# A change to a kernel

A Trainium2 kernel in raw Bass. Each change is traced through the code before it is run; then its result is given, and at the end why.

## The inputs

From the reference program:

~~~python
D_MODEL = 1024
BATCH = 1
SEQ = 2048
DEPTH = 1
DEC_BATCH = 1
DEC_SEQ = 64
PAST_LEN = 512
CHUNK = 64
EPS = 1e-6
GLA_HEADS = 4
GLA_DK = 64
GLA_DV = 128
GLA_KW = GLA_HEADS * GLA_DK
GLA_VW = GLA_HEADS * GLA_DV
GLA_RANK = 16
GLA_TAU = 16.0
POOL_WINDOWS = (2, 4, 8, 16)
POOL_GROUPS = 4
POOL_GW = 128
POOL_W = POOL_GROUPS * POOL_GW
POOL_BUF = 15
GDN_HEADS = 4
GDN_DK = 128
GDN_DV = 128
GDN_KW = GDN_HEADS * GDN_DK
GDN_VW = GDN_HEADS * GDN_DV
CONV_W = 4
GDN_CONV_CH = 2 * GDN_KW + GDN_VW
N_BRANCH = 3
SPLIT_SIZES = (GLA_KW, GLA_KW, GLA_VW, GLA_RANK, GLA_VW,
               POOL_W, POOL_W,
               GDN_CONV_CH, GDN_HEADS, GDN_HEADS, GDN_VW,
               N_BRANCH * D_MODEL)
D_IN = sum(SPLIT_SIZES)
kernel_name = 'hybrid_gla_pool_gdn_stream_step'
_drawn_inputs = setup_inputs
def setup_inputs(seed: int = 0) -> dict:
    key = jax.random.key(seed)
    ks = jax.random.split(key, 24)
    f32 = jnp.float32
    def nrm(k, shape, scale):
        return jax.random.normal(k, shape, f32) * scale
    dt = jnp.exp(jax.random.uniform(ks[21], (DEPTH, GDN_HEADS), f32, math.log(1e-3), math.log(1e-1)))
    return {
        'x_prompt': nrm(ks[0], (BATCH, SEQ, D_MODEL), 1.0),
        'x_sample': nrm(ks[1], (DEC_BATCH, DEC_SEQ, D_MODEL), 1.0),
        'state_gla': nrm(ks[2], (DEPTH, DEC_BATCH, GLA_HEADS, GLA_DK, GLA_DV), 0.3),
        'state_gdn': nrm(ks[3], (DEPTH, DEC_BATCH, GDN_HEADS, GDN_DK, GDN_DV), 0.1),
        'cache_gdn_conv': nrm(ks[4], (DEPTH, DEC_BATCH, CONV_W - 1, GDN_CONV_CH), 1.0),
        'cache_pool': nrm(ks[5], (DEPTH, DEC_BATCH, POOL_BUF, POOL_W), 1.0),
        'norm_pre': 1.0 + nrm(ks[6], (DEPTH, D_MODEL), 0.05),
        'w_in': nrm(ks[7], (DEPTH, D_MODEL, D_IN), D_MODEL ** -0.5),
        'gla_wf2': nrm(ks[8], (DEPTH, GLA_RANK, GLA_KW), GLA_RANK ** -0.5),
        'gla_bf': nrm(ks[9], (DEPTH, GLA_KW), 0.1),
        'gla_norm': 1.0 + nrm(ks[10], (DEPTH, GLA_VW), 0.05),
        'gla_wo': nrm(ks[11], (DEPTH, GLA_VW, D_MODEL), GLA_VW ** -0.5),
        'pool_w': nrm(ks[12], (DEPTH, POOL_GROUPS, POOL_GW, POOL_GW), POOL_GW ** -0.5),
        'pool_scale': 1.0 + nrm(ks[13], (DEPTH, POOL_W), 0.1),
        'pool_wo': nrm(ks[14], (DEPTH, POOL_W, D_MODEL), POOL_W ** -0.5),
        'gdn_conv': nrm(ks[15], (DEPTH, CONV_W, GDN_CONV_CH), CONV_W ** -0.5),
        'gdn_a_log': jnp.log(jax.random.uniform(ks[16], (DEPTH, GDN_HEADS), f32, 1.0, 16.0)),
        'gdn_dt_bias': dt + jnp.log(-jnp.expm1(-dt)),
        'gdn_norm': 1.0 + nrm(ks[17], (DEPTH, GDN_VW), 0.05),
        'gdn_wo': nrm(ks[18], (DEPTH, GDN_VW, D_MODEL), GDN_VW ** -0.5),
        'w_out': nrm(ks[19], (DEPTH, D_MODEL, D_MODEL), D_MODEL ** -0.5),
        'norm_post': 1.0 + nrm(ks[20], (DEPTH, D_MODEL), 0.05),
    }
def setup_inputs(seed=0):
    import zlib
    import numpy as np
    out = dict(_drawn_inputs(seed))
    spreads = {}
    factors = {}
    for name, (base, spread) in spreads.items():
        noise = np.random.default_rng([zlib.crc32(name.encode()), seed]).standard_normal(out[name].shape)
        drawn = base * np.exp(spread * noise) if base else spread * noise
        out[name] = jnp.asarray(drawn.astype(out[name].dtype))
    for name, factor in factors.items():
        out[name] = (out[name] * factor).astype(out[name].dtype)
    return out
~~~

## The kernel

This version passes the check below. Parts that the changes do not touch are left out, as marked.

~~~python
from contextlib import ExitStack
import concourse.bass as bass
from concourse import mybir
F32 = mybir.dt.float32
F32R = mybir.dt.float32r
ALU = mybir.AluOpType
ACT = mybir.ActivationFunctionType
P = 128
DM = 1024
KD = DM // P
NP_ = 2048
NS_ = 64
NT = NP_ + NS_
TILES = 6
TW = NT // TILES
HEADS = 4
CHUNKS = NP_ // P
EPS = 1e-6
LEVELS = 7
ROW = 2144
POOL_HALO = 15
CONV_HALO = 3
# ... lines 23 to 26 left out
M_UPPER = 0
M_NEG = M_UPPER + P
M_POS = M_NEG + P
# ... lines 30 to 37 left out
F_CONV = F_POOL + 8
# ... lines 39 to 44 stand in the diff
A_COPY = 1
# ... lines 46 to 49 left out
R_LOGF = 8
# ... lines 51 to 54 left out
R_END = 31
# ... lines 56 to 65 left out
    def add(self, semaphore):
        self.semaphores.append(semaphore)
        return semaphore
# ... lines 69 to 81 left out
def norm_phase(nc, d, hi, lo, consts):
    tiles = CHUNKS + 1
    with ExitStack() as ctx, Held(nc) as held:
        def sb(name, shape, dt=F32):
            return ctx.enter_context(nc.sbuf_tensor(name, shape, dt))
        def sem(name):
            return held.add(nc.alloc_semaphore(name))
# ... lines 89 to 96 left out
        turned = ctx.enter_context(nc.psum_tensor("turned", [P, 2, KD, P], F32))
# ... lines 98 to 104 left out
        scaled_ready = sem("scaled_ready")
# ... lines 106 to 111 stand in the diff
                sp.dma_start(consts[:, :], d["consts"]).then_inc(gain_landed, 16)
                sp.dma_start(gain[:, :], d["norm_pre"].to_broadcast([P, DM])).then_inc(gain_landed, 16)
                sp.dma_start(x_in[:, 0], d["x_prompt"][0:P, :]).then_inc(x_landed[0], 16)
                sp.dma_start(x_in[:, 1], d["x_prompt"][P:2 * P, :]).then_inc(x_landed[1], 16)
                with sp.Fori(1, CHUNKS // 2) as i:
# ... lines 117 to 123 left out
            def _(act):
                def statistics(t, i, u):
                    act.wait_ge(x_landed[u], i * 16 + 16)
                    nc.scalar.activation(squares[:, :], x_in[:, u], ACT.Square,
                                         accum_out=sums[:, u:u + 1]).then_inc(sums_ready, 1)
                    act.wait_ge(sums_ready, t + 1)
                    nc.scalar.activation(logs[:, u:u + 1], sums[:, u:u + 1], ACT.Ln, bias=eps[:, 0:1],
                                         scale=1.0 / DM).then_inc(logs_ready, 1)
# ... lines 132 to 149 stand in the diff
                def scale(t, u):
# ... lines 151 to 161 stand in the diff
                scale(1, 1)
                low(0, 0)
# ... lines 164 to 177 stand in the diff
                    pe.wait_ge(scaled_ready, t + 1)
                    for k in range(KD):
                        mm = nc.tensor.transpose(turned[:, u, k], x_scaled[:, u, k * P:(k + 1) * P], ident)
                    mm.then_inc(turned_ready, 1)
# ... lines 182 to 184 left out
                with pe.Fori(1, CHUNKS // 2) as i:
                    for u in range(2):
                        pe.wait_ge(lo_ready, i * 2 + (u - 1))
# ... lines 188 to 194 stand in the diff
        def sem(name):
            return held.add(nc.alloc_semaphore(name))
        w_raw = sb("w_raw", [P, 2, DM])
        w_hi = sb("w_hi", [P, 2, KD, P], F32R)
        w_lo = sb("w_lo", [P, 2, KD, P], F32R)
        X = sb("row_x", [P, 2, ROW])
        Y = sb("row_y", [P, 2, ROW])
        T = sb("row_t", [P, ROW])
# ... lines 203 to 211 left out
        zero = sb("zero", [P, 1])
        zeros = zero[:, 0:1].rearrange("p (a b) -> p a b", b=1).to_broadcast([P, KD, P])
        ones = consts[:, C_ONES:C_ONES + P]
        zero_set = sem("zero_set")
# ... lines 216 to 219 left out
        dense_ready = sem("dense_ready")
# ... lines 221 to 244 left out
        norm_ready = sem("norm_ready")
# ... lines 246 to 251 stand in the diff
        with nc.Block() as block:
            @block.gpsimd
            def _(pool):
                def split(i, f, p):
                    pool.wait_ge(w_landed[p], i * 16 + 16)
                    raw = w_raw[:, p].rearrange("p (k m) -> p k m", k=KD)
                    nc.gpsimd.tensor_tensor(w_hi[:, p], raw, zeros, ALU.add).then_inc(w_high, 1)
# ... lines 259 to 272 left out
            def _(pe):
                def project(f, p, own, before):
                    pe.wait_ge(w_split, f + 1)
                    for t in range(TILES):
                        if t >= 2:
# ... lines 278 to 289 stand in the diff
                    return act_free, n
# ... lines 291 to 493 left out
            def _(dve):
# ... lines 495 to 646 left out
                conv_silu(8, 1, last=True)
                conv(9, 0, 4 * 16)
                conv_silu(9, 0, last=True)
                conv(10, 1, 5 * 16)
# ... lines 651 to 661 stand in the diff
                    sp.dma_start(w_raw[:, p], d["w_in"][bass.ds(f, 1)].rearrange("a p n -> p (a n)")) \
                        .then_inc(w_landed[p], 16)
                load(0, 0, 0)
# ... lines 665 to 683 left out
                def store(dst, row, ready, count, stored):
                    sp.wait_ge(ready, count)
                    sp.dma_start(dst, row).then_inc(stored, 16)
# ... lines 687 to 694 left out
                store(feat[:, R_LOGF], T[:, 0:NT], logf_ready, 1, special_stored)
                copied(1, 1)
                copied(1, 0)
                store(feat[:, R_LOGF + 1], T[:, 0:NT], logf_ready, 2, special_stored)
                store(feat[:, R_GB], X[:, 0, 0:NT], logf_ready, 2, special_stored)
# ... lines 700 to 705 stand in the diff
                        sp.wait_ge(dve_free, i * (2 * TILES) + (2 - p) * TILES)
                        sp.dma_start(feat[:, bass.ds(i * 2 + (R_GLA_Z + 1 - p), 1)]
# ... lines 708 to 730 left out
                with sp.Fori(0, EARLY_GATES // 2 - 2) as i:
                    for p in (1, 0):
                        load_next(i * 2 + (F_GATE + 3 - p), p)
                        sp.wait_ge(act_free, i * (2 * TILES) + (A_GATE + 2 - p) * TILES)
                        sp.dma_start(gates[:, bass.ds(i * 2 + (1 - p), 1)].rearrange("p a n -> p (a n)"),
                                     Y[:, p, 0:NT]).then_inc(gate_stored[p], 16)
                for n in range(EARLY_GATES - 4, EARLY_GATES):
# ... lines 738 to 746 stand in the diff
            return ctx.enter_context(nc.sbuf_tensor(name, shape, dt))
        def bank(name, shape=(P, HEADS, P)):
# ... lines 749 to 754 stand in the diff
        decay_beta = sb("decay_beta", [P, 2, HEADS])
        g_col = sb("g_col", [P, HEADS])
# ... lines 757 to 777 stand in the diff
        F = sb("F", [P, LEVELS + 2, 2, P])
        KF = sb("KF", [P, LEVELS + 1, 2, P])
        QF = sb("QF", [P, LEVELS + 1, 2, P])
        masked = sb("masked", [P, HEADS, LEVELS, HALF])
        gla_att = sb("gla_att", [P, HEADS, P])
        gla_v = sb("gla_v", [P, HEADS, P])
# ... lines 784 to 790 stand in the diff
        x_bank = bank("x_bank")
        pair_bank = bank("pair_bank", (P, 8, HALF))
        gate_bank = bank("gate_bank", (P, 2, 512))
        ring = [bank("ring0"), bank("ring1"), bank("ring2")]
        ident = consts[:, C_IDENT:C_IDENT + P]
# ... lines 796 to 812 left out
        S = {n: held.add(nc.alloc_semaphore(n)) for n in PE_ + DVE_ + ACT_ + POOL_}
        z_ready = held.add(nc.alloc_semaphore("z_ready"))
        z_taken = held.add(nc.alloc_semaphore("z_taken"))
        xt_products = held.add(nc.alloc_semaphore("xt_products"))
        xt_updated = held.add(nc.alloc_semaphore("xt_updated"))
        x_turned = held.add(nc.alloc_semaphore("x_turned"))
        x_taken = held.add(nc.alloc_semaphore("x_taken"))
# ... lines 820 to 825 stand in the diff
        gate_stored = [held.add(nc.alloc_semaphore(f"late_gate_stored{p}")) for p in range(2)]
        in_landed = [held.add(nc.alloc_semaphore(f"in_landed{p}")) for p in range(2)]
        masks_landed = held.add(nc.alloc_semaphore("masks_landed"))
        eps_ready = held.add(nc.alloc_semaphore("eps_ready"))
        state_landed = held.add(nc.alloc_semaphore("state_landed"))
        state_stored = held.add(nc.alloc_semaphore("state_stored"))
        state_zero = held.add(nc.alloc_semaphore("state_zero"))
        out_stored = held.add(nc.alloc_semaphore("out_stored"))
        outg_stored = held.add(nc.alloc_semaphore("outg_stored"))
        feat, outs, gates = d["feat"], d["branch_out"], d["gates"]
        def now(eng, name, c):
            eng.wait_ge(S[name], c + (2 if name in EARLY else 1))
        def before(eng, name, c):
            assert name in EARLY, name
            eng.wait_ge(S[name], c + 1)
# ... lines 841 to 844 left out
        def half_of(h):
            return slice(64 * (h % 2), 64 * (h % 2) + 64)
        def levels_of(n):
            return n.bit_length() - 1
        with nc.Block() as block:
            @block.sync
# ... lines 851 to 866 stand in the diff
                    now(sp, "out_ready", c)
                    sp.dma_start(outs[:, 8:12, bass.ds(c * P, n)], out_sb[0][:, :, 0:n]).then_inc(out_stored, 16)
                sp.sem_inc(out_stored, 16)
                sp.sem_inc(outg_stored, 16)
# ... lines 871 to 891 stand in the diff
                sp.dma_start(d["new_gdn_prompt"].rearrange("h d v -> d h v"), state[:, :, :]).then_inc(state_stored, 16)
# ... lines 893 to 910 left out
            def per_chunk(eng, chunk):
                with eng.Fori(0, CHUNKS // 2) as i:
                    chunk(i * 2, i, 0, P)
                    chunk(i * 2 + 1, i, 1, P)
                chunk(CHUNKS, CHUNKS // 2, 0, NS_)
            @block.tensor
            def _(pe):
                matmul, transpose = nc.tensor.matmul, nc.tensor.transpose
                def chunk(c, i, p, n):
                    I = inputs[:, p]
                    L = levels_of(n)
# ... lines 922 to 936 stand in the diff
                    pe.wait_ge(in_landed[p], i * 16 + 16)
                    before(pe, "SSQ_taken", c)
                    transpose(ring[0][0:n, 0], I[:, R_GB, 0:n], ident).then_inc(S["gbt"], 1)
                    before(pe, "SSQg_taken", c)
# ... lines 941 to 1056 left out
                                    start=False, stop=True)
                    mm.then_inc(S["Og"], 1)
# ... lines 1059 to 1065 stand in the diff
                    now(pe, "q_dec_ready", c)
                    now(pe, "U_taken", c)
                    for h in range(HEADS):
                        matmul(ring[0][:, h, 0:n], U[0:n, h], att[0:n, h, 0:n], start=True, stop=False)
# ... lines 1070 to 1090 left out
            def _(act):
# ... lines 1092 to 1151 left out
                act.sem_inc(gate_taken, 2)
                per_chunk(act, chunk)
# ... lines 1154 to 1173 stand in the diff
                    tt(k_dec[:, :, 0:n], I[:, R_GDN_K:R_GDN_K + 4, 0:n], e_row[:, :, 0:n],
                       ALU.mult).then_inc(S["k_dec_ready"], 1)
                    now(pool, "KK_taken", c)
                    tt(M0[0:n, :, 0:n], M[0:n, :, 0:n], over_heads(masks[0:n, M_LOW:M_LOW + n]),
                       ALU.mult).then_inc(S["M0_ready"], 1)
# ... lines 1179 to 1184 stand in the diff
                    for b in range(2):
                        last = tt(QF[:, :, b, 0:n], q[:, :, b].to_broadcast([P, LEVELS + 1, n]),
                                  F[:, 0:LEVELS + 1, b, 0:n], ALU.mult)
# ... lines 1188 to 1193 stand in the diff
                    for l in range(L):
                        s = 1 << l
                        own = second_halves(gla_att[0:n, :, 0:n], s)
                        ins = tt(own, own, halves_packed(masked[0:n, :, l, 0:n // 2], s), ALU.add)
                        if l < L - 1:
                            ins.then_inc(att_added, 1)
# ... lines 1200 to 1214 stand in the diff
                def chunk(c, i, p, n):
                    I = inputs[:, p]
                    L = levels_of(n)
                    def over_heads(x, m=HEADS):
                        return x.rearrange("p (a b) -> p a b", a=1).to_broadcast([n, m, n])
                    def per_token(x, w=P):
                        return x.rearrange("p (a b) -> p a b", b=1).to_broadcast([n, HEADS, w])
                    beta = decay_beta[0:n, 1]
                    dve.wait_ge(in_landed[p], i * 16 + 16)
                    for b in range(2):
                        last = nc.vector.tensor_tensor_scan(b_sum[:, b, 0:n], ones[:, 0:n], I[:, R_LOGF + b, 0:n],
# ... lines 1226 to 1255 left out
                    for h in range(HEADS):
                        last = stt(M[0:n, h, 0:n], ring[1][0:n, h, 0:n], beta[:, h:h + 1], dec_kk[0:n, h, 0:n],
# ... lines 1258 to 1264 left out
                    for b in range(2):
                        k = I[:, R_GLA_K + b:R_GLA_K + b + 1, 0:n].to_broadcast([P, LEVELS + 1, n])
                        last = tt(KF[:, :, b, 0:n], k, F[:, 1:LEVELS + 2, b, 0:n], ALU.mult)
                    last.then_inc(S["KF_ready"], 1)
                    now(dve, "m0t", c)
                    tt(XT[0:n, :, 0:n], over_heads(ident[0:n, 0:n]), ring[1][0:n, :, 0:n],
# ... lines 1271 to 1277 stand in the diff
                           level_masks[0:n, 0:L, 0:n // 2], ALU.mult).then_inc(pairs_masked, 1)
                    for l in range(1, L):
# ... lines 1280 to 1287 left out
                        if l == 1:
                            now(dve, "diag", c)
                            tt(gla_att[0:n, :, 0:n], ring[0][0:n, :, 0:n], over_heads(ident[0:n, 0:n]),
                               ALU.mult).then_inc(S["diag_taken"], 1)
# ... lines 1292 to 1294 left out
                        new = second_halves(XT[0:n, :, 0:n], s)
# ... lines 1296 to 1306 stand in the diff
                    now(dve, "dS", c)
                    for h in range(HEADS):
                        last = stt(state[:, h], state[:, h], e_row[:, h, n - 1:n], ring[1][:, h], ALU.mult, ALU.add)
                    last.then_inc(S["dS_taken"], 1)
                    now(dve, "dSg", c)
                    for h in range(HEADS):
                        rows = half_of(h)
                        last = stt(gla_state[rows, h], gla_state[rows, h], F[rows, 0, h // 2, n - 1:n],
# ... lines 1315 to 1324 left out
class LateWeights:
    FIRST = 4
    BYTES = 4
# ... lines 1328 to 1346 left out
def branch_phase(nc, d, late):
    K = 12
    TT = 256
    TILES_B = NP_ // TT
    with ExitStack() as ctx, Held(nc) as held:
        def sb(name, shape, dt=F32):
            return ctx.enter_context(nc.sbuf_tensor(name, shape, dt))
        def sem(name):
            return held.add(nc.alloc_semaphore(name))
# ... lines 1356 to 1363 left out
        part = sb("part", [P, 2, TT])
        merged = sb("merged", [P, 2, TT])
# ... lines 1366 to 1373 left out
        outs, gates = d["branch_out"], d["gates"]
        def load_o(sp, t, n=TT):
            sp.dma_start(o_raw[:, :, 0:n], outs[:, :, bass.ds(t * TT, n)]).then_inc(o_landed, 16)
        def load_gates(sp, t, half, n=TT):
# ... lines 1378 to 1407 left out
                def store(t, m, n=TT):
                    sp.wait_ge(merged_ready, t * KD + (m + 1))
                    sp.dma_start(d["merged"][:, m, bass.ds(t * TT, n)], merged[:, m % 2, 0:n]) \
                        .then_inc(merged_stored[m % 2], 16)
# ... lines 1412 to 1461 left out
                def low(t, p, n):
                    dve.wait_ge(o_high, t + 1)
                    nc.vector.tensor_tensor(o_lo[:, p, :, 0:n], o_raw[:, :, 0:n],
                                            o_hi[:, p, :, 0:n].bitcast(F32), ALU.subtract).then_inc(o_split, 1)
# ... lines 1466 to 1507 left out
def output_phase(nc, d, late):
    with ExitStack() as ctx, Held(nc) as held:
        def sb(name, shape, dt=F32):
            return ctx.enter_context(nc.sbuf_tensor(name, shape, dt))
        def sem(name):
            return held.add(nc.alloc_semaphore(name))
        w_hi = sb("wout_hi", [P, KD, DM], F32R)
        w_lo = sb("wout_lo", [P, KD, DM], F32R)
# ... lines 1516 to 1552 left out
                def load(t, p, n=P):
                    x = d["x_prompt"][bass.ds(t * P, P), :] if n == P else d["x_sample"]
                    sp.dma_start(m_raw[:, p, :, 0:n], d["merged"][:, :, bass.ds(t * P, n)]).then_inc(m_landed[p], 16)
                    sp.dma_start(x_in[0:n, p], x).then_inc(x_landed[p], 16)
                def store(t, p, n=P):
                    y_out = d["y_prompt"][bass.ds(t * P, P), :] if n == P else d["y_sample"]
                    sp.wait_ge(result_ready, t + 1)
                    sp.dma_start(y_out, result[0:n, p]).then_inc(stored[p], 16)
# ... lines 1561 to 1576 left out
                def high(t, i, p, n):
                    act.wait_ge(m_landed[p], i * 16 + 16)
                    if not (isinstance(t, int) and t < 2):
                        act.wait_ge(y_ready, t - 1)
                    nc.scalar.copy(m_hi[:, p, :, 0:n], m_raw[:, p, :, 0:n]).then_inc(m_high, 1)
                def statistics(t, p, n):
                    act.wait_ge(y_ready, t + 1)
                    if not (isinstance(t, int) and t < 2):
                        act.wait_ge(normed_ready, t - 1)
                    nc.scalar.activation(squares[0:n], y[0:n, p], ACT.Square,
                                         accum_out=stat[0:n, p, 0:1]).then_inc(sum_ready, 1)
                    act.wait_ge(sum_ready, t + 1)
                    nc.scalar.activation(stat[0:n, p, 1:2], stat[0:n, p, 0:1], ACT.Ln, bias=eps[0:n, 0:1],
                                         scale=1.0 / DM).then_inc(log_ready, 1)
                    act.wait_ge(log_ready, t + 1)
                    nc.scalar.activation(stat[0:n, p, 2:3], stat[0:n, p, 1:2], ACT.Exp,
                                         scale=-0.5).then_inc(rstd_ready, 1)
# ... lines 1594 to 1643 left out
                def low(t, p, n):
                    dve.wait_ge(m_high, t + 1)
                    nc.vector.tensor_tensor(m_lo[:, p, :, 0:n], m_raw[:, p, :, 0:n],
                                            m_hi[:, p, :, 0:n].bitcast(F32), ALU.subtract).then_inc(m_split, 1)
# ... lines 1648 to 1683 left out
def program(nc, d):
    with Held(nc) as held:
# ... lines 1686 to 1699 stand in the diff
def shape_constants():
    import numpy as np
    c = np.zeros((P, C_END), np.float32)
    m = np.zeros((P, M_END), np.float32)
# ... lines 1704 to 1711 left out
    for n in range(LEVELS):
        s = 1 << n
        low = (row // (2 * s) == col // (2 * s)) & (row // s % 2 == 1) & (col // s % 2 == 0)
# ... lines 1715 to 1724 left out
        part = w[:, cols:cols + P]
# ... lines 1726 to 1759 left out
_OUTS = {
    "y_prompt": (NP_, DM), "y_sample": (NS_, DM),
    "new_gla_prompt": (HEADS, 64, P), "new_gdn_prompt": (HEADS, P, P),
    "new_conv_prompt": (P, 12, CONV_HALO), "new_pool_prompt": (P, 4, POOL_HALO),
# ... lines 1764 to 1770 stand in the diff
    from concourse.bass_utils import run_bass_kernel_spmd
# ... lines 1772 to 1791 left out
~~~

## The check

Each version is built for the chip and then run in the instruction-level simulator with its race detector on. The run must end, and the outputs must be finite and agree with the reference within bounds. A version can fail by a data race, a semaphore race, a deadlock, NaN or inf, wrong values, a read of memory that it has not written, or a refusal by the build. The simulator fills memory that was never written with NaN and refuses most reads of bytes that still belong to an earlier tile.

## Change 1, to the kernel above

~~~diff
--- before.py
+++ after.py
@@ -39,6 +39,7 @@
 F_GATE = F_CONV + 12
 F_END = F_GATE + 24
 LATE_GATES = CHUNKS
+HALF_TOKENS = NT // 2
 EARLY_GATES = 24 - LATE_GATES
 F_LATE = F_GATE + EARLY_GATES
 A_SPECIAL = 0
@@ -106,6 +107,12 @@
         turned_ready = sem("turned_ready")
         hi_ready = sem("hi_ready")
         lo_ready = sem("lo_ready")
+        MIDDLE = HALF_TOKENS // P
+        CUT = HALF_TOKENS - MIDDLE * P
+        def pieces(t, n, where):
+            if where is None:
+                return ((0, slice(MIDDLE * P, HALF_TOKENS), slice(0, CUT)), (1, slice(0, P - CUT), slice(CUT, P)))
+            return ((where, bass.ds(t * P - where * HALF_TOKENS, n), slice(0, n)),)
         with nc.Block() as block:
             @block.sync
             def _(sp):
@@ -132,18 +139,28 @@
                     act.wait_ge(logs_ready, t + 1)
                     nc.scalar.activation(rstd[:, u:u + 1], logs[:, u:u + 1], ACT.Exp,
                                          scale=-0.5).then_inc(rstd_ready, 1)
-                def high(t, u, n=P):
+                def high(t, u, n=P, where=0):
                     act.wait_ge(turned_ready, t + 1)
-                    nc.scalar.copy(hi[:, :, bass.ds(t * P, n)], turned[:, u, :, 0:n]).then_inc(hi_ready, 1)
+                    for half, cols, own in pieces(t, n, where):
+                        last = nc.scalar.copy(hi[half][:, :, cols], turned[:, u, :, own])
+                    last.then_inc(hi_ready, 1)
+                def pair(i, where):
+                    statistics(i * 2 + 1, i, 1)
+                    high(i * 2, 0, where=where)
+                    statistics(i * 2 + 2, i + 1, 0)
+                    high(i * 2 + 1, 1, where=where)
                 use_log_exp_tables(nc)
                 act.wait_ge(eps_set, 1)
                 statistics(0, 0, 0)
-                with act.Fori(0, CHUNKS // 2) as i:
-                    statistics(i * 2 + 1, i, 1)
-                    high(i * 2, 0)
-                    statistics(i * 2 + 2, i + 1, 0)
-                    high(i * 2 + 1, 1)
-                high(CHUNKS, 0, NS_)
+                with act.Fori(0, MIDDLE // 2) as i:
+                    pair(i, 0)
+                statistics(MIDDLE + 1, MIDDLE // 2, 1)
+                high(MIDDLE, 0, where=None)
+                statistics(MIDDLE + 2, MIDDLE // 2 + 1, 0)
+                high(MIDDLE + 1, 1, where=1)
+                with act.Fori(MIDDLE // 2 + 1, CHUNKS // 2) as i:
+                    pair(i, 1)
+                high(CHUNKS, 0, NS_, 1)
             @block.vector
             def _(dve):
                 nc.vector.memset(eps[:, :], EPS).then_inc(eps_set, 1)
@@ -151,11 +168,19 @@
                     dve.wait_ge(rstd_ready, t + 1)
                     nc.vector.scalar_tensor_tensor(x_scaled[:, u], x_in[:, u], rstd[:, u:u + 1], gain[:, :],
                                                    ALU.mult, ALU.mult).then_inc(scaled_ready, 1)
-                def low(t, u, n=P):
+                def low(t, u, n=P, where=0):
                     dve.wait_ge(hi_ready, t + 1)
-                    nc.vector.tensor_tensor(lo[:, :, bass.ds(t * P, n)], turned[:, u, :, 0:n],
-                                            hi[:, :, bass.ds(t * P, n)].bitcast(F32),
-                                            ALU.subtract).then_inc(lo_ready, 1)
+                    for half, cols, own in pieces(t, n, where):
+                        last = nc.vector.tensor_tensor(lo[half][:, :, cols], turned[:, u, :, own],
+                                                       hi[half][:, :, cols].bitcast(F32), ALU.subtract)
+                    last.then_inc(lo_ready, 1)
+                def pair(i, where, second):
+                    dve.wait_ge(turned_ready, i * 2)
+                    scale(i * 2 + 1, 1)
+                    low(i * 2, 0, where=where)
+                    dve.wait_ge(turned_ready, i * 2 + 1)
+                    scale(i * 2 + 2, 0)
+                    low(i * 2 + 1, 1, where=second)
                 dve.wait_ge(gain_landed, 32)
                 scale(0, 0)
                 dve.wait_ge(rstd_ready, 2)
@@ -164,14 +189,12 @@
                 dve.wait_ge(turned_ready, 1)
                 scale(2, 0)
                 low(1, 1)
-                with dve.Fori(1, CHUNKS // 2) as i:
-                    dve.wait_ge(turned_ready, i * 2)
-                    scale(i * 2 + 1, 1)
-                    low(i * 2, 0)
-                    dve.wait_ge(turned_ready, i * 2 + 1)
-                    scale(i * 2 + 2, 0)
-                    low(i * 2 + 1, 1)
-                low(CHUNKS, 0, NS_)
+                with dve.Fori(1, MIDDLE // 2) as i:
+                    pair(i, 0, 0)
+                pair(MIDDLE // 2, None, 1)
+                with dve.Fori(MIDDLE // 2 + 1, CHUNKS // 2) as i:
+                    pair(i, 1, 1)
+                low(CHUNKS, 0, NS_, 1)
             @block.tensor
             def _(pe):
                 def turn(t, u):
@@ -188,7 +211,7 @@
                         turn(i * 2 + u, u)
                 pe.wait_ge(lo_ready, CHUNKS - 1)
                 turn(CHUNKS, 0)
-def project_phase(nc, d, hi, lo, h_all, consts):
+def project_phase(nc, d, hi, lo, consts):
     with ExitStack() as ctx, Held(nc) as held:
         def sb(name, shape, dt=F32):
             return ctx.enter_context(nc.sbuf_tensor(name, shape, dt))
@@ -246,6 +269,7 @@
         qkv_ready = sem("qkv_ready")
         qkv_stored = [sem("qkv_stored0"), sem("qkv_stored1")]
         caches_stored = sem("caches_stored")
+        h_saved = sem("h_saved")
         gate_stored = [sem("gate_stored0"), sem("gate_stored1")]
         feat, gates, outs = d["feat"], d["gates"], d["branch_out"]
         PARAMS = 12 * 16
@@ -278,12 +302,13 @@
                             pe.wait_ge(own[0], own[1] * TILES + (t - 1))
                         elif before is not None:
                             pe.wait_ge(before[0], before[1] * TILES + (TILES + t - 1))
+                        h_hi, h_lo = hi[t // 3], lo[t // 3]
                         for k in range(KD):
-                            cols = slice(t * TW, (t + 1) * TW)
+                            cols = slice(t % 3 * TW, (t % 3 + 1) * TW)
                             out = dense[:, t % 2, 0:TW]
-                            nc.tensor.matmul(out, w_hi[:, p, k], hi[:, k, cols], start=(k == 0), stop=False)
-                            nc.tensor.matmul(out, w_hi[:, p, k], lo[:, k, cols], start=False, stop=False)
-                            mm = nc.tensor.matmul(out, w_lo[:, p, k], hi[:, k, cols], start=False,
+                            nc.tensor.matmul(out, w_hi[:, p, k], h_hi[:, k, cols], start=(k == 0), stop=False)
+                            nc.tensor.matmul(out, w_hi[:, p, k], h_lo[:, k, cols], start=False, stop=False)
+                            mm = nc.tensor.matmul(out, w_lo[:, p, k], h_hi[:, k, cols], start=False,
                                                   stop=(k == KD - 1))
                         mm.then_inc(dense_ready, 1)
                 def by_act(n):
@@ -651,11 +676,6 @@
                 conv_silu(10, 1, last=True)
                 conv(11, 0, 5 * 16)
                 conv_silu(11, 0, last=True)
-                for t in range(TILES):
-                    dve.wait_ge(dense_ready, (F_LATE - 1) * TILES + t + 1)
-                    cols = slice(t * TW, (t + 1) * TW)
-                    nc.vector.tensor_tensor(h_all[:, :, cols], hi[:, :, cols].bitcast(F32),
-                                            lo[:, :, cols].bitcast(F32), ALU.add)
             @block.sync
             def _(sp):
                 def load(i, f, p):
@@ -700,6 +720,8 @@
                 with sp.Fori(2, 4) as i:
                     for p in (1, 0):
                         copied(i, p)
+                sp.dma_start(d["h_second"][:, 0], hi[1][:, :, :].bitcast(F32)).then_inc(h_saved, 16)
+                sp.dma_start(d["h_second"][:, 1], lo[1][:, :, :].bitcast(F32)).then_inc(h_saved, 16)
                 with sp.Fori(0, 4) as i:
                     for p in (1, 0):
                         load_next(i * 2 + (F_SILU + 1 - p), p)
@@ -738,9 +760,10 @@
                     p = 1 - n % 2
                     store(gates[:, n], Y[:, p, 0:NT], act_free, (A_GATE + n + 1) * TILES, gate_stored[p])
                 sp.wait_ge(caches_stored, 4 * 16)
+                sp.wait_ge(h_saved, 2 * 16)
                 for p in range(2):
                     sp.wait_ge(gate_stored[p], EARLY_GATES // 2 * 16)
-def chunk_phase(nc, d, consts, h_all, late):
+def chunk_phase(nc, d, consts, h_hi, h_lo, late):
     TURNS = LEVELS - 2
     with ExitStack() as ctx, Held(nc) as held:
         def sb(name, shape, dt=F32):
@@ -749,6 +772,9 @@
             return ctx.enter_context(nc.psum_tensor(name, list(shape), F32))
         masks = sb("masks", [P, M_END])
         gate_w = sb("gate_w", [P, 2, KD, P])
+        gate_w_hi = sb("gate_w_hi", [P, 2, KD, P], F32R)
+        gate_w_lo = sb("gate_w_lo", [P, 2, KD, P], F32R)
+        zero = sb("chunk_zero", [P, 1])
         gate_row = sb("gate_row", [P, 2, TW])
         eps = sb("chunk_eps", [P, 1])
         inputs = sb("inputs", [P, 2, R_END, P])
@@ -757,21 +783,18 @@
         g_row = sb("g_row", [P, HEADS, P])
         e_row = sb("e_row", [P, HEADS, P])
         d_col = sb("d_col", [P, HEADS])
-        diff = sb("diff", [P, HEADS, P])
         dec_kk = sb("dec_kk", [P, HEADS, P])
         dec_qk = sb("dec_qk", [P, HEADS, P])
         M = sb("M", [P, HEADS, P])
         M0 = sb("M0", [P, HEADS, P])
         X = sb("X", [P, HEADS, P])
         XT = sb("XT", [P, HEADS, P])
-        XTb = sb("XTb", [P, HEADS, P])
         Z = sb("Z", [P, HEADS, HALF])
         att = sb("att", [P, HEADS, P])
         k_dec = sb("k_dec", [P, HEADS, P])
         q_dec = sb("q_dec", [P, HEADS, P])
         k_tok = sb("k_tok", [P, HEADS, P])
         v_tok = sb("v_tok", [P, HEADS, P])
-        rhs = sb("rhs", [P, HEADS, P])
         U = sb("U", [P, HEADS, P])
         state = sb("state", [P, HEADS, P])
         b_sum = sb("b_sum", [P, 2, P])
@@ -784,7 +807,6 @@
         gla_k = sb("gla_k", [P, 2, P])
         gla_state = sb("gla_state", [P, HEADS, P])
         sq = [sb("sq_gdn", [P, HEADS, P]), sb("sq_gla", [P, HEADS, P])]
-        oz = [sb("oz_gdn", [P, HEADS, P]), sb("oz_gla", [P, HEADS, P])]
         out_sb = [sb("out_gdn", [P, HEADS, P]), sb("out_gla", [P, HEADS, P])]
         level_bank = bank("level_bank", (P, 2, HEADS, HALF))
         z_bank, xt_bank = level_bank[:, 0], level_bank[:, 1]
@@ -820,6 +842,11 @@
         pairs_ready = held.add(nc.alloc_semaphore("pairs_ready"))
         pairs_masked = held.add(nc.alloc_semaphore("pairs_masked"))
         att_added = held.add(nc.alloc_semaphore("att_added"))
+        h_landed = [held.add(nc.alloc_semaphore(f"h_landed{t}")) for t in range(3)]
+        h_good = [held.add(nc.alloc_semaphore(f"h_good{t}")) for t in range(3)]
+        gate_w_high = held.add(nc.alloc_semaphore("gate_w_high"))
+        gate_w_split = held.add(nc.alloc_semaphore("gate_w_split"))
+        zero_set = held.add(nc.alloc_semaphore("chunk_zero_set"))
         gate_w_landed = [held.add(nc.alloc_semaphore(f"gate_w_landed{p}")) for p in range(2)]
         gate_ready = held.add(nc.alloc_semaphore("gate_ready"))
         gate_taken = held.add(nc.alloc_semaphore("gate_taken"))
@@ -851,16 +878,28 @@
             def _(sp):
                 def load(c, p, n=P):
                     sp.dma_start(inputs[:, p, :, 0:n], feat[:, :, bass.ds(c * P, n)]).then_inc(in_landed[p], 16)
-                def load_gate_w(block, p):
-                    sp.dma_start(gate_w[:, p].rearrange("p k m -> p (k m)"),
-                                 d["w_in"][bass.ds(block + F_LATE, 1)].rearrange("a p n -> p (a n)")) \
-                        .then_inc(gate_w_landed[p], 16)
-                def store_gates(c):
-                    for t in range(TILES):
-                        sp.wait_ge(gate_taken, c * TILES + (t + 3))
-                        sp.dma_start(gates[:, bass.ds(c + EARLY_GATES, 1), t * TW:(t + 1) * TW]
-                                     .rearrange("p a n -> p (a n)"), gate_row[:, t % 2]) \
-                            .then_inc(gate_stored[t % 2], 16)
+                def load_gate_w(c, r, half):
+                    block = c * 2 + (F_LATE + r - half * LATE_GATES)
+                    sp.dma_start(gate_w[:, r].rearrange("p k m -> p (k m)"),
+                                 d["w_in"][bass.ds(block, 1)].rearrange("a p n -> p (a n)")) \
+                        .then_inc(gate_w_landed[r], 16)
+                def gate_traffic(c, half, next_half):
+                    if next_half is not None:
+                        sp.wait_ge(gate_w_split, c * 2 + 1)
+                        load_gate_w(c + 1, 0, next_half)
+                    for T in range(TILES):
+                        r, t = T // 3, T % 3
+                        sp.wait_ge(gate_taken, c * TILES + (T + 3))
+                        sp.dma_start(gates[:, bass.ds(c * 2 + (EARLY_GATES + r - half * LATE_GATES), 1),
+                                           half * HALF_TOKENS + t * TW:half * HALF_TOKENS + (t + 1) * TW]
+                                     .rearrange("p a n -> p (a n)"), gate_row[:, T % 2]) \
+                            .then_inc(gate_stored[T % 2], 16)
+                        if T == 0 and next_half is not None:
+                            sp.wait_ge(gate_w_split, c * 2 + 2)
+                            load_gate_w(c + 1, 1, next_half)
+                    if half == 1 and next_half is not None:
+                        for t in range(3):
+                            sp.sem_inc(h_good[t], 1)
                 def store(c, n=P):
                     now(sp, "outg_ready", c)
                     sp.dma_start(outs[:, 0:4, bass.ds(c * P, n)], out_sb[1][:, :, 0:n]).then_inc(outg_stored, 16)
@@ -871,21 +910,34 @@
                 for q in range(2):
                     sp.sem_inc(gate_stored[q], 16)
                 load(0, 0)
-                load_gate_w(0, 0)
+                for r in range(2):
+                    load_gate_w(0, r, 0)
                 sp.dma_start(masks[:, :], d["masks"]).then_inc(masks_landed, 16)
                 load(1, 1)
-                load_gate_w(1, 1)
-                with sp.Fori(0, CHUNKS // 2 - 1) as i:
+                for t in range(3):
+                    sp.sem_inc(h_good[t], CHUNKS // 2)
+                def outputs(c, p):
+                    store(c)
+                    load(c + 2, p)
+                with sp.Fori(0, CHUNKS // 4 - 1) as i:
                     for p in range(2):
-                        c = i * 2 + p
-                        store_gates(c)
-                        load_gate_w(i * 2 + (p + 2), p)
-                        store(c)
-                        load(i * 2 + (p + 2), p)
-                store_gates(CHUNKS - 2)
+                        gate_traffic(i * 2 + p, 0, 0)
+                        outputs(i * 2 + p, p)
+                gate_traffic(CHUNKS // 2 - 2, 0, 0)
+                outputs(CHUNKS // 2 - 2, 0)
+                gate_traffic(CHUNKS // 2 - 1, 0, 1)
+                outputs(CHUNKS // 2 - 1, 1)
+                for t in range(3):
+                    sp.wait_ge(h_landed[t], 2 * 16)
+                    sp.sem_inc(h_good[t], 1)
+                with sp.Fori(CHUNKS // 4, CHUNKS // 2 - 1) as i:
+                    for p in range(2):
+                        gate_traffic(i * 2 + p, 1, 1)
+                        outputs(i * 2 + p, p)
+                gate_traffic(CHUNKS - 2, 1, 1)
                 store(CHUNKS - 2)
                 load(CHUNKS, 0, NS_)
-                store_gates(CHUNKS - 1)
+                gate_traffic(CHUNKS - 1, 1, None)
                 store(CHUNKS - 1)
                 now(sp, "dS_taken", CHUNKS - 1)
                 now(sp, "dSg_taken", CHUNKS - 1)
@@ -922,15 +974,20 @@
                     sample = isinstance(c, int) and c == CHUNKS
                     steps = [0]
                     def gate_products(count):
+                        count *= 3
                         for g in range(steps[0], 0 if sample else steps[0] + count):
-                            t, k = g // KD, g % KD
-                            if g == 0:
-                                pe.wait_ge(gate_w_landed[p], i * 16 + 16)
-                            if k == 0:
-                                pe.wait_ge(gate_taken, c * TILES + (t + 1))
-                            mm = matmul(gate_bank[:, t % 2, 0:TW], gate_w[:, p, k],
-                                        h_all[:, k, t * TW:(t + 1) * TW], start=(k == 0), stop=(k == KD - 1))
-                            if k == KD - 1:
+                            T, k, part = g // (3 * KD), g // 3 % KD, g % 3
+                            r, t = T // 3, T % 3
+                            if g % (9 * KD) == 0:
+                                pe.wait_ge(gate_w_split, c * 2 + (r + 1))
+                            if k == 0 and part == 0:
+                                pe.wait_ge(gate_taken, c * TILES + (T + 1))
+                                pe.wait_ge(h_good[t], c + 1)
+                            w = gate_w_lo if part == 2 else gate_w_hi
+                            h = h_lo if part == 1 else h_hi
+                            mm = matmul(gate_bank[:, T % 2, 0:TW], w[:, r, k], h[:, k, t * TW:(t + 1) * TW],
+                                        start=(k == 0 and part == 0), stop=(k == KD - 1 and part == 2))
+                            if k == KD - 1 and part == 2:
                                 mm.then_inc(gate_ready, 1)
                         steps[0] += count
                     gate_products(4)
@@ -1059,7 +1116,7 @@
                     now(pe, "R_taken", c)
                     now(pe, "XTb_ready", c)
                     for h in range(HEADS):
-                        mm = matmul(ring[2][0:n, h], XTb[0:n, h, 0:n], rhs[0:n, h], start=True, stop=True)
+                        mm = matmul(ring[2][0:n, h], XT[0:n, h, 0:n], U[0:n, h], start=True, stop=True)
                     mm.then_inc(S["U"], 1)
                     gate_products(3)
                     now(pe, "kdtg_taken", c)
@@ -1154,20 +1211,35 @@
             @block.gpsimd
             def _(pool):
                 tt = nc.gpsimd.tensor_tensor
-                def chunk(c, i, p, n):
+                zeros = zero[:, 0:1].rearrange("p (a b) -> p a b", b=1).to_broadcast([P, KD, P])
+                def split_gate_w(c, r):
+                    pool.wait_ge(gate_w_landed[r], c * 16 + 16)
+                    tt(gate_w_hi[:, r], gate_w[:, r], zeros, ALU.add).then_inc(gate_w_high, 1)
+                    pool.wait_ge(gate_w_high, c * 2 + (r + 1))
+                    tt(gate_w_lo[:, r], gate_w[:, r], gate_w_hi[:, r].bitcast(F32),
+                       ALU.subtract).then_inc(gate_w_split, 1)
+                def load_h(t):
+                    pool.wait_ge(gate_taken, (CHUNKS // 2 - 1) * TILES + (t + 6))
+                    cols = slice(t * TW, (t + 1) * TW)
+                    for part, h in enumerate((h_hi, h_lo)):
+                        nc.gpsimd.dma_start(h[:, :, cols], d["h_second"][:, part, :, cols].bitcast(F32R)) \
+                            .then_inc(h_landed[t], 16)
+                def chunk(c, p, n):
                     I = inputs[:, p]
+                    sample = isinstance(c, int) and c == CHUNKS
+                    swap = isinstance(c, int) and c == CHUNKS // 2 - 1
                     def over_heads(x):
                         return x.rearrange("p (a b) -> p a b", a=1).to_broadcast([n, HEADS, n])
                     now(pool, "grow_taken", c)
                     now(pool, "gcol_taken", c)
-                    tt(diff[0:n, :, 0:n], g_row[0:n, :, 0:n],
+                    before(pool, "QK_taken", c)
+                    tt(dec_qk[0:n, :, 0:n], g_row[0:n, :, 0:n],
                        g_col[0:n].rearrange("p (a b) -> p a b", b=1).to_broadcast([n, HEADS, n]),
                        ALU.subtract).then_inc(S["diff_ready"], 1)
                     now(pool, "diff_ready", c)
                     before(pool, "KK_taken", c)
-                    tt(dec_kk[0:n, :, 0:n], diff[0:n, :, 0:n], over_heads(masks[0:n, M_POS:M_POS + n]), ALU.add)
-                    before(pool, "QK_taken", c)
-                    tt(dec_qk[0:n, :, 0:n], diff[0:n, :, 0:n], over_heads(masks[0:n, M_NEG:M_NEG + n]),
+                    tt(dec_kk[0:n, :, 0:n], dec_qk[0:n, :, 0:n], over_heads(masks[0:n, M_POS:M_POS + n]), ALU.add)
+                    tt(dec_qk[0:n, :, 0:n], dec_qk[0:n, :, 0:n], over_heads(masks[0:n, M_NEG:M_NEG + n]),
                        ALU.add).then_inc(S["dec_args"], 1)
                     now(pool, "e_row_ready", c)
                     before(pool, "O", c)
@@ -1179,6 +1251,9 @@
                     now(pool, "M0_ready", c)
                     tt(X[0:n, :, 0:n], over_heads(ident[0:n, 0:n]), M0[0:n, :, 0:n],
                        ALU.subtract).then_inc(S["X_ready"], 1)
+                    if not sample:
+                        pool.wait_ge(gate_taken, c * TILES + 2)
+                        split_gate_w(c, 1)
                     now(pool, "F_ready", c)
                     before(pool, "Og", c)
                     q = I[:, R_GLA_Q:R_GLA_Q + 2, 0:n].rearrange("p (l b) t -> p l b t", l=1)
@@ -1188,6 +1263,9 @@
                     last.then_inc(S["QF_ready"], 1)
                     tt(q_dec[:, :, 0:n], I[:, R_GDN_Q:R_GDN_Q + 4, 0:n], e_row[:, :, 0:n],
                        ALU.mult).then_inc(S["q_dec_ready"], 1)
+                    if not (isinstance(c, int) and c >= CHUNKS - 1):
+                        pool.wait_ge(gate_ready, c * TILES + 3)
+                        split_gate_w(c + 1, 0)
                     now(pool, "diag_taken", c)
                     pool.wait_ge(pairs_masked, c * HEADS + (HEADS + 1))
                     L = levels_of(n)
@@ -1200,15 +1278,31 @@
                             pool.wait_ge(att_added, c * (LEVELS - 1) + (l + 1))
                         else:
                             ins.then_inc(S["gla_att_ready"], 1)
+                    if swap:
+                        load_h(0)
+                        load_h(1)
                     now(pool, "rs_ready", c)
                     now(pool, "O_scaled", c)
-                    pool.wait_ge(out_stored, c * 16 + 16)
-                    tt(out_sb[0][:, :, 0:n], oz[0][:, :, 0:n], sq[0][:, :, 0:n], ALU.mult).then_inc(S["out_ready"], 1)
+                    tt(out_sb[0][:, :, 0:n], out_sb[0][:, :, 0:n], sq[0][:, :, 0:n], ALU.mult).then_inc(S["out_ready"], 1)
                     now(pool, "rsg_ready", c)
-                    pool.wait_ge(outg_stored, c * 16 + 16)
-                    tt(out_sb[1][:, :, 0:n], oz[1][:, :, 0:n], sq[1][:, :, 0:n], ALU.mult).then_inc(S["outg_ready"], 1)
+                    tt(out_sb[1][:, :, 0:n], out_sb[1][:, :, 0:n], sq[1][:, :, 0:n], ALU.mult).then_inc(S["outg_ready"], 1)
+                    if swap:
+                        load_h(2)
                 preload(pool, POOL_)
-                per_chunk(pool, chunk)
+                nc.gpsimd.memset(zero[:, :], 0.0).then_inc(zero_set, 1)
+                pool.wait_ge(zero_set, 1)
+                split_gate_w(0, 0)
+                with pool.Fori(0, CHUNKS // 4 - 1) as i:
+                    chunk(i * 2, 0, P)
+                    chunk(i * 2 + 1, 1, P)
+                chunk(CHUNKS // 2 - 2, 0, P)
+                chunk(CHUNKS // 2 - 1, 1, P)
+                with pool.Fori(CHUNKS // 4, CHUNKS // 2 - 1) as i:
+                    chunk(i * 2, 0, P)
+                    chunk(i * 2 + 1, 1, P)
+                chunk(CHUNKS - 2, 0, P)
+                chunk(CHUNKS - 1, 1, P)
+                chunk(CHUNKS, 0, NS_)
             @block.vector
             def _(dve):
                 tt, stt, cp = nc.vector.tensor_tensor, nc.vector.scalar_tensor_tensor, nc.vector.tensor_copy
@@ -1271,7 +1365,7 @@
                        ALU.subtract).then_inc(S["m0t_taken"], 1)
                     now(dve, "R", c)
                     now(dve, "vt_taken", c)
-                    tt(rhs[0:n], v_tok[0:n], ring[2][0:n], ALU.subtract).then_inc(S["R_taken"], 1)
+                    tt(U[0:n], v_tok[0:n], ring[2][0:n], ALU.subtract).then_inc(S["R_taken"], 1)
                     def take_pairs(h):
                         dve.wait_ge(pairs_ready, c * HEADS + h + 1)
                         tt(masked[0:n, h, 0:L, 0:n // 2], pair_bank[0:n, 0:L, 0:n // 2],
@@ -1296,11 +1390,11 @@
                         tt(new, new, halves_packed(xt_bank[0:n, :, 0:n // 2], s),
                            ALU.subtract).then_inc(xt_updated, 1)
                     dve.wait_ge(xt_updated, c * (LEVELS - 1) + (L - 1))
-                    tt(XTb[0:n, :, 0:n], XT[0:n, :, 0:n], per_token(beta, n), ALU.mult).then_inc(S["XTb_ready"], 1)
+                    tt(XT[0:n, :, 0:n], XT[0:n, :, 0:n], per_token(beta, n), ALU.mult).then_inc(S["XTb_ready"], 1)
                     def scale_outputs(name, which, z):
                         now(dve, name + "_squared", c)
-                        before(dve, "out_ready" if which == 0 else "outg_ready", c)
-                        tt(oz[which][:, :, 0:n], ring[which][:, :, 0:n], I[:, z:z + 4, 0:n],
+                        dve.wait_ge(out_stored if which == 0 else outg_stored, c * 16 + 16)
+                        tt(out_sb[which][:, :, 0:n], ring[which][:, :, 0:n], I[:, z:z + 4, 0:n],
                            ALU.mult).then_inc(S[name + "_scaled"], 1)
                     scale_outputs("Og", 1, R_GLA_Z)
                     scale_outputs("O", 0, R_GDN_Z)
@@ -1686,14 +1780,15 @@
         h_offset = (nc.sbuf_base + 31) // 32 * 32
         late = LateWeights(nc, held, h_offset)
         with ExitStack() as ctx:
-            h_all = nc.alloc_sbuf_tensor_at("h_all", [P, KD, NT], F32, offset=h_offset)
-            hi = ctx.enter_context(nc.sbuf_tensor("h_hi", [P, KD, NT], F32R))
+            def halves(context, names):
+                return [context.enter_context(nc.sbuf_tensor(n, [P, KD, HALF_TOKENS], F32R)) for n in names]
+            hi_0, lo_0 = halves(ctx, ("h_hi_first", "h_lo_first"))
             consts = ctx.enter_context(nc.sbuf_tensor("constants", [P, C_END], F32))
             with ExitStack() as early:
-                lo = early.enter_context(nc.sbuf_tensor("h_lo", [P, KD, NT], F32R))
-                norm_phase(nc, d, hi, lo, consts)
-                project_phase(nc, d, hi, lo, h_all, consts)
-            chunk_phase(nc, d, consts, h_all, late)
+                hi_1, lo_1 = halves(early, ("h_hi_second", "h_lo_second"))
+                norm_phase(nc, d, (hi_0, hi_1), (lo_0, lo_1), consts)
+                project_phase(nc, d, (hi_0, hi_1), (lo_0, lo_1), consts)
+            chunk_phase(nc, d, consts, hi_0, lo_0, late)
         with nc.sbuf_tensor("late_bytes", [P, late.words], F32):
             branch_phase(nc, d, late)
             output_phase(nc, d, late)
@@ -1764,7 +1859,8 @@
     "new_gla_sample": (HEADS, 64, P), "new_gdn_sample": (HEADS, P, P),
     "new_conv_sample": (P, 12, CONV_HALO), "new_pool_sample": (P, 4, POOL_HALO),
 }
-_SCRATCH = {"feat": (P, R_END, NT), "gates": (P, 24, NT), "branch_out": (P, 12, NT), "merged": (P, KD, NT)}
+_SCRATCH = {"feat": (P, R_END, NT), "gates": (P, 24, NT), "branch_out": (P, 12, NT), "merged": (P, KD, NT),
+            "h_second": (P, 2, KD, HALF_TOKENS)}
 def kernel(**inputs):
     import numpy as np
     import concourse.bacc as bacc
~~~

### Trace

1. Hunks in order.
- `HALF_TOKENS` = 2112 // 2 = 1056.
- Norm phase: `MIDDLE` = 8, `CUT` = 32; `high` and `low` write `hi[half]`, `lo[half]`; loops split at chunk 8.
- Project phase: matmuls read `hi[t // 3]`; the `h_all` adds go; SP stores the second halves to `h_second` on `h_saved`.
- Chunk phase: new `gate_w_hi`, `gate_w_lo`, `zero`; `diff`, `XTb`, `rhs`, `oz` go; new `h_landed`, `h_good`, `gate_w_high`, `gate_w_split`, `zero_set`.
- SP: `gate_traffic`, loads per `r`.
- PE: three matmuls per step; the `U` matmul reads `XT`, `U`.
- Pool: `split_gate_w`, `load_h`, `dec_qk` and `out_sb` updated in place.
- DVE: writes `U`, `XT` in place, `out_sb`.
- `program`: four half tensors, scratch `h_second`.

2. Norm indices. Chunk 7 writes columns 896:1024 of half 0. Chunk 8 writes half 0 columns 1024:1056 and half 1 columns 0:96. Chunk 9: 1152 − 1056 = 96, so 96:224. Chunk 16: 2048 − 1056 = 992, 64 wide, ending at 1056. ACT runs pairs 0..3, chunks 8 and 9, pairs 5..7, chunk 16; DVE covers the same 17 chunks. `hi_ready` rises once per chunk, on the last copy; the PSUM page's strict FIFO statement concerns the queue, and the two copies write disjoint bytes. `low` reads both after `dve.wait_ge(hi_ready, t + 1)`.

3. Project phase. TW = 352 and 3 × 352 = 1056, so `t % 3 * TW` tiles each half exactly. The removed block held only DVE waits on `dense_ready` and no increments. The stores only read `hi[1]`, `lo[1]`, bitcast to F32, so SP casts nothing; `sp.wait_ge(h_saved, 2 * 16)` is the full count.

4. Space per partition. Before: `hi` 67,584 B plus `lo` 67,584 B; now four halves of 33,792 B, the same in the early phases. Chunk phase holds 67,584 B either way, gains 2 × 8,192 B and loses five 2,048 B tiles: about +6 KiB. The total cannot be formed; `LateWeights` (lines 1328 to 1346) is left out.

5. Weight semaphores. SP loads both `r` for chunk 0, then one per `r` for chunks 1..15; `pool.wait_ge(gate_w_landed[r], c * 16 + 16)` matches. Splits run (0,0), (0,1), (1,0), (1,1), so `gate_w_split` reaches 2c + r + 1 after (c, r), which PE awaits at g = 0 and g = 72. Is `gate_w[:, 0]` reloaded too early? `sp.wait_ge(gate_w_split, c * 2 + 1)` is the end of split (c,0). Is `gate_w_hi[:, 0]` overwritten under PE? `pool.wait_ge(gate_ready, c * TILES + 3)` covers T = 0..2. For r = 1, `gate_taken` starts at 2, so `c * TILES + 2` means all 6c tiles of earlier chunks were taken. Blocks: c = 7 gives `F_LATE` + 14, + 15; c = 8, half 1 gives 16 − 16 = 0 again; c = 15 ends at + 15.

6. `load_h`. At c = 7 the wait is 42 + t + 6 = 48, 49, 50; less the preload of 2 that is tiles T = 3, 4, 5 of chunk 7 taken, the last readers of column block t. The F32R destination is a cast by the Trainium skill page "DMA: Bandwidth & Descriptors", legal only from GpSimd, where it is issued. `h_good` is 8 at the start (PE needs c + 1 ≤ 8), 9 after `sp.wait_ge(h_landed[t], 2 * 16)`, then + 1 at the end of `gate_traffic` for c = 8..14, reaching 16 for chunk 15. For c = 8..14 the increment for chunk c + 1 follows SP's waits for chunk c's tiles. Could Pool block PE in chunk 7? `load_h(1)` needs T = 4, step 40 of 48, done before PE needs `gla_att_ready`; likewise T = 2 must finish before PE needs `diag_taken`'s followers. The step positions are in lines 941 to 1056, left out.

7. In-place `U`, `XT`, `out_sb`. PE reads `U` and increments `S["U"]`; the later overwrite of `U` is left out. `XT` is scaled after `dve.wait_ge(xt_updated, ...)`. DVE writes `out_sb` after `out_stored` reaches c × 16 + 16, the preload plus c stores; Pool multiplies after `now(pool, "O_scaled", c)`. For `out_sb[1]` `rsg_ready` is awaited too, after `O_scaled`, which DVE raises in `scale_outputs("O", 0, R_GDN_Z)`, behind `scale_outputs("Og", 1, R_GLA_Z)`.

8. `dec_qk` on Pool, per chunk:
- A: `tt(dec_qk, g_row, g_col, ALU.subtract).then_inc(S["diff_ready"], 1)`, after `before(pool, "QK_taken", c)`, which orders it behind the previous chunk's reader.
- `now(pool, "diff_ready", c)` orders B and C behind A.
- B: `tt(dec_kk[...], dec_qk[...], masks M_POS, ALU.add)` reads `dec_qk` and carries no `then_inc`.
- C: `tt(dec_qk[...], dec_qk[...], masks M_NEG, ALU.add).then_inc(S["dec_args"], 1)` writes the same bytes, 128 partitions × 512 floats.

Does anything order C's write behind B's read? No wait stands between them, and B increments nothing that a wait could use. Before the change B and C both read `diff` and wrote different tensors, so the pair had no hazard; the change creates a write after read. The Trainium skill page "GPSIMD Engine Reference" warns that completion of one Pool instruction does not hold back the next: each core starts the next when its own share is done. That warning speaks of data crossing cores; here each core reads and writes its own 16 partitions, which is the reason the silicon might give right values. It states no guarantee that B's reads finish before C's writes in a form a semaphore records. Elsewhere the Pool code waits between its own dependent instructions (`att_added`, `gate_w_high`, `M0_ready`), but those are read after write, so they do not settle this case. The pair is unordered by any semaphore on every schedule, first in chunk 0.

9. Neighbours of the splits. `zero` is written by `nc.gpsimd.memset` and awaited through `zero_set` before `split_gate_w(0, 0)`. The next write of `gate_w_hi[:, r]` follows the previous subtraction's read through a chain: `gate_w_split` to PE, then `gate_ready` or `gate_taken` back to Pool. All operands are SBUF. PE opens each tile with `start=(k == 0 and part == 0)` in its own bank of `gate_bank`, 352 ≤ 512 columns.

10. Weighing. Indices and semaphore counts close wherever they are printed. The deadlock question of step 6 and the space of step 4 turn on lines left out and give no finding. The one defect that the printed lines show is step 8: B reads `dec_qk`, C overwrites it, nothing between them, met in chunk 0 before any swap logic runs. If same-engine write after read is accepted as ordered, the version probably passes. The forecast is a data race on `dec_qk`, with moderate confidence.

Verdict before the run: it fails with a data race (chance of passing: 42 in 100).

### Result

The version passed the check.

## Why change 1 passed

A near version read memory that it had not written, or went out of bounds:

~~~text
RuntimeError: Attempt to read data for sbuf tensor h_hi_first (id: 9) accessed memory that's potentially conflicting with
  - h_bytes_6678 (line 1775, 
~~~

From that version to this one (the hunks that bear on the fault; one other is left out):

~~~diff
--- before.py
+++ after.py
@@ -764,5 +764,5 @@
                 for p in range(2):
                     sp.wait_ge(gate_stored[p], EARLY_GATES // 2 * 16)
-def chunk_phase(nc, d, consts, h_hi, h_lo, h_bytes, late):
+def chunk_phase(nc, d, consts, h_hi, h_lo, late):
     TURNS = LEVELS - 2
     with ExitStack() as ctx, Held(nc) as held:
@@ -844,4 +844,5 @@
         att_added = held.add(nc.alloc_semaphore("att_added"))
         h_landed = [held.add(nc.alloc_semaphore(f"h_landed{t}")) for t in range(3)]
+        h_good = [held.add(nc.alloc_semaphore(f"h_good{t}")) for t in range(3)]
         gate_w_high = held.add(nc.alloc_semaphore("gate_w_high"))
         gate_w_split = held.add(nc.alloc_semaphore("gate_w_split"))
@@ -897,12 +898,7 @@
                             sp.wait_ge(gate_w_split, c * 2 + 2)
                             load_gate_w(c + 1, 1, next_half)
-                        if swap and r == 1:
-                            cols = slice(t * TW, (t + 1) * TW)
-                            for part in range(2):
-                                sp.dma_start(h_bytes[:, part, :, cols], d["h_second"][:, part, :, cols]) \
-                                    .then_inc(h_landed[t], 16)
                     if half == 1 and next_half is not None:
                         for t in range(3):
-                            sp.sem_inc(h_landed[t], 32)
+                            sp.sem_inc(h_good[t], 1)
                 def store(c, n=P):
                     now(sp, "outg_ready", c)
@@ -917,8 +913,8 @@
                 for r in range(2):
                     load_gate_w(0, r, 0)
-                for t in range(3):
-                    sp.sem_inc(h_landed[t], 32 * (CHUNKS // 2))
                 sp.dma_start(masks[:, :], d["masks"]).then_inc(masks_landed, 16)
                 load(1, 1)
+                for t in range(3):
+                    sp.sem_inc(h_good[t], CHUNKS // 2)
                 def outputs(c, p):
                     store(c)
@@ -930,6 +926,9 @@
                 gate_traffic(CHUNKS // 2 - 2, 0, 0)
                 outputs(CHUNKS // 2 - 2, 0)
-                gate_traffic(CHUNKS // 2 - 1, 0, 1, swap=True)
+                gate_traffic(CHUNKS // 2 - 1, 0, 1)
                 outputs(CHUNKS // 2 - 1, 1)
+                for t in range(3):
+                    sp.wait_ge(h_landed[t], 2 * 16)
+                    sp.sem_inc(h_good[t], 1)
                 with sp.Fori(CHUNKS // 4, CHUNKS // 2 - 1) as i:
                     for p in range(2):
@@ -984,5 +983,5 @@
                             if k == 0 and part == 0:
                                 pe.wait_ge(gate_taken, c * TILES + (T + 1))
-                                pe.wait_ge(h_landed[t], c * 32 + 32)
+                                pe.wait_ge(h_good[t], c + 1)
                             w = gate_w_lo if part == 2 else gate_w_hi
                             h = h_lo if part == 1 else h_hi
@@ -1220,7 +1219,14 @@
                     tt(gate_w_lo[:, r], gate_w[:, r], gate_w_hi[:, r].bitcast(F32),
                        ALU.subtract).then_inc(gate_w_split, 1)
-                def chunk(c, i, p, n):
+                def load_h(t):
+                    pool.wait_ge(gate_taken, (CHUNKS // 2 - 1) * TILES + (t + 6))
+                    cols = slice(t * TW, (t + 1) * TW)
+                    for part, h in enumerate((h_hi, h_lo)):
+                        nc.gpsimd.dma_start(h[:, :, cols], d["h_second"][:, part, :, cols].bitcast(F32R)) \
+                            .then_inc(h_landed[t], 16)
+                def chunk(c, p, n):
                     I = inputs[:, p]
                     sample = isinstance(c, int) and c == CHUNKS
+                    swap = isinstance(c, int) and c == CHUNKS // 2 - 1
                     def over_heads(x):
                         return x.rearrange("p (a b) -> p a b", a=1).to_broadcast([n, HEADS, n])
@@ -1273,4 +1279,7 @@
                         else:
                             ins.then_inc(S["gla_att_ready"], 1)
+                    if swap:
+                        load_h(0)
+                        load_h(1)
                     now(pool, "rs_ready", c)
                     now(pool, "O_scaled", c)
@@ -1278,14 +1287,21 @@
                     now(pool, "rsg_ready", c)
                     tt(out_sb[1][:, :, 0:n], out_sb[1][:, :, 0:n], sq[1][:, :, 0:n], ALU.mult).then_inc(S["outg_ready"], 1)
+                    if swap:
+                        load_h(2)
                 preload(pool, POOL_)
                 nc.gpsimd.memset(zero[:, :], 0.0).then_inc(zero_set, 1)
                 pool.wait_ge(zero_set, 1)
                 split_gate_w(0, 0)
-                with pool.Fori(0, CHUNKS // 2 - 1) as i:
-                    chunk(i * 2, i, 0, P)
-                    chunk(i * 2 + 1, i, 1, P)
-                chunk(CHUNKS - 2, None, 0, P)
-                chunk(CHUNKS - 1, None, 1, P)
-                chunk(CHUNKS, None, 0, NS_)
+                with pool.Fori(0, CHUNKS // 4 - 1) as i:
+                    chunk(i * 2, 0, P)
+                    chunk(i * 2 + 1, 1, P)
+                chunk(CHUNKS // 2 - 2, 0, P)
+                chunk(CHUNKS // 2 - 1, 1, P)
+                with pool.Fori(CHUNKS // 4, CHUNKS // 2 - 1) as i:
+                    chunk(i * 2, 0, P)
+                    chunk(i * 2 + 1, 1, P)
+                chunk(CHUNKS - 2, 0, P)
+                chunk(CHUNKS - 1, 1, P)
+                chunk(CHUNKS, 0, NS_)
             @block.vector
             def _(dve):
@@ -1773,6 +1789,5 @@
                 norm_phase(nc, d, (hi_0, hi_1), (lo_0, lo_1), consts)
                 project_phase(nc, d, (hi_0, hi_1), (lo_0, lo_1), consts)
-            h_bytes = nc.alloc_sbuf_tensor_at("h_bytes", [P, 2, KD, HALF_TOKENS], F32, offset=h_offset)
-            chunk_phase(nc, d, consts, hi_0, lo_0, h_bytes, late)
+            chunk_phase(nc, d, consts, hi_0, lo_0, late)
         with nc.sbuf_tensor("late_bytes", [P, late.words], F32):
             branch_phase(nc, d, late)
~~~

The riskiest access is the refill of the first-half tensors with the second half's data during chunk 7. The near version made that refill under a second name laid over the same bytes, `nc.alloc_sbuf_tensor_at("h_bytes", ..., offset=h_offset)`, with SP writing `h_bytes[:, part, :, cols]`, while the gate matmuls kept reading `h_hi` and `h_lo`. The message names that pair: a read of `h_hi_first` conflicting with `h_bytes_6678`. The rule comes from the message and the check: most reads of bytes that still belong to another tensor are refused, this one among them. Whether the refusal came at the first gate read or after the swap is not printed.

The passing version drops `h_bytes`, and `load_h` writes `h[:, :, cols]`, the tensors the matmuls read. That destination is F32R; as step 6 noted, a float32r destination always casts and only GpSimd may cast, which fits `nc.gpsimd.dma_start`.

Order before the write: `pool.wait_ge(gate_taken, ...)` at 48, 49, 50 means tiles T = 3, 4, 5 of chunk 7 were taken, given the preload of 2. Order after it: `sp.wait_ge(h_landed[t], 2 * 16)` lifts `h_good[t]` from 8 to 9, the value chunk 8 awaits. No run shows whether the alias would have done harm on a chip.

The trace in hindsight. Step 8 saw rightly that "The pair is unordered by any semaphore on every schedule". The false step is step 10, which called this "The one defect that the printed lines show" and forecast a race. It assumed that the race detector would report this pair, B's read of `dec_qk` and C's write in place over the same slice, for want of a semaphore. Every operand in both instructions is sliced `[0:n]` from partition 0, so each core rewrites only what it read, and C itself reads the same slice of `dec_qk` that B read and that it overwrites. The Trainium skill page "GPSIMD Engine Reference" warns only of reading what a different core wrote, and says a core takes up the next instruction after finishing its share. The run accepted the pair; that settles nothing about the chip.

Step 6 closed the swap with correct counts but never said that `load_h` writes under the names the matmuls read, the deciding property. Step 6 also tied `load_h(1)` to `gla_att_ready` wrongly: Pool issues the instruction that increments `gla_att_ready` before it reaches `load_h(0)`, so those waits cannot delay that increment and hold back only the Pool work after them, such as `out_ready`. Step 4 counted the chunk phase's added space correctly: 16,384 − 10,240 = 6,144 B, the small `zero` tile aside.

To carry over. When a change refills a live SBUF tensor in mid-phase, check that the DMA writes under the name the later matmuls read and, for an F32R destination, is issued from GpSimd. Where two consecutive Pool instructions read the same slice of a tensor and the second overwrites exactly that slice in place, as B and C do with `dec_qk`, do not forecast a race from the missing semaphore alone.
